# A change to a kernel

A Trainium2 kernel in raw Bass. Each change is traced through the code before it is run; then its result is given, and at the end why.

## The inputs

From the reference program:

~~~python
D_MODEL = 1024
BATCH = 1
SEQ = 1024
DEPTH = 1
DEC_BATCH = 8
DEC_SEQ = 8
PAST_LEN = 1024
PAGE_SIZE = 128
HEAD_DIM = 64
NSA_HEADS = 8
NSA_KV_HEADS = 2
NSA_GROUP = NSA_HEADS // NSA_KV_HEADS
CMP_BLOCK = 32
CMP_STRIDE = 16
CMP_HIDDEN = 2 * HEAD_DIM
SEL_BLOCK = 64
N_SELECT = 16
WINDOW = 512
FOX_HEADS = 8
N_BUCKETS = 32
MAX_DISTANCE = 128
D_FF = 2816
CONV_W = 3
PLE_DIM = 256
Q_BLOCK = 128
ALPHA = (2.0 * DEPTH) ** 0.25
BETA = (8.0 * DEPTH) ** -0.25
LN_EPS = 1e-5
NSA_Q_W = NSA_HEADS * HEAD_DIM
NSA_KV_W = NSA_KV_HEADS * HEAD_DIM
NSA_GATE_W = NSA_HEADS * 3
FOX_W = FOX_HEADS * HEAD_DIM
IN_SPLITS = (NSA_Q_W, 6 * NSA_KV_W, NSA_GATE_W, FOX_W, FOX_W, FOX_W, FOX_HEADS, D_MODEL, D_MODEL)
D_IN = sum(IN_SPLITS)
kernel_name = "hybrid_nsa_fox_decoder_step"
~~~

The reference program's inputs, by name, type and shape:

~~~text
x_prompt: float32 [1, 1024, 1024]
x_sample: float32 [8, 8, 1024]
p_prompt: float32 [1, 1, 1024, 256]
p_sample: float32 [1, 8, 8, 256]
cache_fox_kv: float32 [1, 80, 128, 2, 8, 64]
cache_fox_logf: float32 [1, 80, 128, 8]
cache_nsa_kv: float32 [1, 80, 128, 4, 2, 64]
state_nsa_win: float32 [1, 8, 512, 2, 2, 64]
state_ffn_conv: float32 [1, 8, 2, 2816]
page_table: int32 [8, 8]
w_in: float32 [1, 1024, 4896]
b_forget: float32 [1, 8]
nsa_cmp_pe: float32 [1, 2, 32, 64]
nsa_cmp_w1: float32 [1, 2, 32, 64, 128]
nsa_cmp_w2: float32 [1, 2, 128, 64]
rel_bias: float32 [32, 8]
w_branch_a: float32 [1, 512, 1024]
w_branch_b: float32 [1, 512, 1024]
w_out: float32 [1, 1024, 1024]
ln1_g: float32 [1, 1024]
ln1_b: float32 [1, 1024]
ln2_g: float32 [1, 1024]
ln2_b: float32 [1, 1024]
w_ffn_up: float32 [1, 1024, 2816]
w_ffn_gate: float32 [1, 1024, 2816]
ffn_conv_w: float32 [1, 3, 2816]
ffn_conv_b: float32 [1, 2816]
w_ffn_down: float32 [1, 2816, 1024]
w_ple: float32 [1, 256, 1024]
w_ple_gate: float32 [1, 1024, 1024]
~~~

## The kernel

This version passes the check below. Parts that the changes do not touch are left out, as marked.

~~~python
from contextlib import ExitStack
import concourse.bass as bass
from concourse import mybir
F32 = mybir.dt.float32
I32 = mybir.dt.int32
ALU = mybir.AluOpType
ACT = mybir.ActivationFunctionType
P = 128
D = 1024
KD = D // P
T = 1024
NREQ, TQ = 8, 8
PAST = 1024
PAGE = 128
NPAGE = PAST // PAGE
R = T + NREQ * TQ
NT = (R + P - 1) // P
RP = NT * P
NTP = T // P
HD = 64
NG, NKVH = 4, 2
FW = 512
CMP_N = (T - 32) // 16 + 1
# ... lines 24 to 26 left out
NFF = DFF // P
# ... lines 28 to 30 left out
SCALE = HD ** -0.5
# ... lines 32 to 34 left out
C_NQ, C_KV, C_FQ, C_FK = 0, 512, 1304, 1816
C_GA, C_GB = 2848, 3872
W_N = 1824
DIST0 = PAST + TQ - 1
NDIST = 1160
# ... lines 40 to 42 left out
CMP, SLC, WIN, FOX = 0, 1, 2, 3
def split(w, n=512):
    return [(s, min(n, w - s)) for s in range(0, w, n)]
class Core:
    def __init__(self, nc, dram, ctx):
        self.nc, self.dram, self.ctx, self.live = nc, dram, ctx, []
        self.ps = ctx.enter_context(nc.psum_tensor("ps", [P, 8, 512], F32))
        self.bank = self.ps[:].rearrange("p b n -> p (b n)")
    def sems(self, *names):
        new = [self.nc.alloc_semaphore(name=n) for n in names]
        self.live += new
        return new
# ... lines 55 to 58 left out
        return self.nc.dram_tensor(name, shape, F32, kind="Internal").ap()
# ... lines 60 to 70 left out
        self.w_rows = view(arena, 0, KD, W_N)
        self.fk = view(arena, 24064, FW)
        self.x_rows = view(arena, 25600, 2, D)
        self.kv4, self.win_gate = view(arena, 31744, 2, 512), view(arena, 32768, 2, 288)
        self.onehot, self.rev = view(arena, 0, 2 * NDIST, rows=33), view(arena, 2320, 2 * NDIST, rows=8)
        self.w1, self.w2, self.pe = view(arena, 4640, 2, 16, P), view(arena, 8736, 2, HD), view(arena, 8864, 2, 16)
        self.rawT, self.hid, self.raw = view(arena, 8896, 4, 8, 64), view(arena, 10944, 2, 2, CMP_N), view(arena, 11196, 4, 4, 2, HD)
        self.neg_c = view(arena, 13244, T, rows=8)
        self.table, self.bf, self.one = view(arena, 15616, 8, rows=33), view(arena, 15624, 8), view(arena, 15632, 1)
        self.logfT = view(arena, 25600, RP, rows=8)
        self.gate_steps = [view(arena, 26752 + NT * 8 * j, NT, 8) for j in range(6)]
        self.pe_sums = view(arena, 27184, 2, P)
        self.logf_pages, self.past = view(arena, 24576, NPAGE, NREQ * 8), view(arena, 32256, PAST + NREQ * TQ, rows=NREQ * 8)
        self.ff = view(arena, 33344, NT, 8)
# ... lines 85 to 87 left out
        self.fkT, self.fv = view(arena, 15872, 4, T), view(arena, 19968, NTP, FW)
        self.kcT, self.vc = view(arena, 24064, 64), view(arena, 24128, P, rows=64)
        self.nmax, self.sums = view(arena, 24256, 4, 2, 2), view(arena, 24272, 4, 2)
        self.bias_win = view(arena, 25088, 2, 2, WINDOW + P)
        self.keyT, self.v_slc, self.v_win = view(arena, 27648, 2, T), view(arena, 29696, NTP, P), view(arena, 30720, NTP, P)
# ... lines 93 to 95 left out
def query_weights(eng, keep, io, g):
    w_in = io["w_in"][0].rearrange("(k p) f -> p k f", p=P)
    for kvh in range(NKVH):
        c = C_NQ + kvh * NG * HD + g * HD
        eng.dma_start(query_place(keep, SLC, g)[:, :, kvh * HD:(kvh + 1) * HD], w_in[:, :, c:c + HD]).then_inc(keep.wn_in[g], 16)
    eng.dma_start(query_place(keep, FOX, g), w_in[:, :, C_FQ + g * P:C_FQ + (g + 1) * P]).then_inc(keep.wf_in[g], 16)
def slc_bias(eng, at, io, turn, there):
    for j in range(2):
        for half in range(2):
            eng.dma_start(at.bias_slc[:, half, j, :], bias_tile(io, half * NG + 2 * turn + j, False, P - T, P, T)).then_inc(there[j], 16)
PIECES = ((0, 512), (512, 800), (800, 1312), (1312, W_N))
def turn_blocks(nc, out, rows):
    m, n = rows.shape[0], rows.shape[1] // P
    for q in range(4):
        for z in range(m // 32):
            ins = nc.vector.transpose(out[q * 32:(q + 1) * 32, :, z * 32:(z + 1) * 32],
                                      rows[z * 32:(z + 1) * 32, :].rearrange("p (c w) -> p c w", c=n)[:, :, q * 32:(q + 1) * 32])
# ... lines 113 to 278 stand in the diff
def load_compressor(eng, io, cw, there):
    for kv in range(2):
        eng.dma_start(cw.w1[:, kv], io["nsa_cmp_w1"][0, kv].rearrange("(l two) d k -> (two d) l k", two=2)).then_inc(there, 16)
        eng.dma_start(cw.w2[:, kv], io["nsa_cmp_w2"][0, kv]).then_inc(there, 16)
        eng.dma_start(cw.pe[:, kv], io["nsa_cmp_pe"][0, kv].rearrange("(l two) d -> (two d) l", two=2), allow_slow_non_contiguous=True).then_inc(there, 16)
COMPRESSOR_DMAS = 6
def position_bias(pe, cw, out):
    for kv in range(2):
        mm = pe.matmul(out[:, kv:kv + 1], cw.pe_sums[:, kv, :], cw.one, start=True, stop=True)
    return mm
def hidden_layer(pe, cw, out):
    for kv in range(2):
        for l in range(16):
            mm = pe.matmul(out[:, kv * 2 * CMP_N:(kv + 1) * 2 * CMP_N].rearrange("p (h n) -> p h n", h=2),
                           cw.w1[:, kv, l, :], cw.rawT[:, 2 * kv:2 * kv + 2, l % 8, l // 8:l // 8 + CMP_N],
                           start=(l == 0), stop=(l == 15))
    return mm
def compressed_kv(pe, cw, out):
    for h in range(2):
        pe.matmul(out[h * HD:(h + 1) * HD, 0:CMP_N], cw.w2[:, 0, :], cw.hid[:, 0, h, :], start=True, stop=True)
# ... lines 299 to 306 stand in the diff
        z, neg_abs, e, ln, w, logf = at.gate_steps
        one, neg_c, table, onehot, rev, raw = at.one, at.neg_c, at.table, at.onehot, at.rev, at.raw
        nsa_ready, fox_ready, nsa_saved, fox_saved = k.sems("nsa_ready", "fox_ready", "nsa_saved", "fox_saved")
        keep.slc_in = k.sems("slc0_bias_in", "slc1_bias_in")
        (bias_in, z_done, act_done, dve_step, logf_done, logf_stored, logf_turned, logfT_done, table_set,
         table_ready, rev_done, rev_stored, toeplitz_done, sums_done, sums_stored, x_kept) = k.sems(
            "bias_in", "z_done", "act_done", "dve_step", "logf_done", "logf_stored", "logf_turned", "logfT_done",
            "table_set", "table_ready", "rev_done", "rev_stored", "toeplitz_done", "sums_done", "sums_stored", "x_kept")
        pe_weighted, = k.sems("pe_weighted")
        (cw_in, raw_in, pb_ready, pb_saved, raw_turned, rawT_a, rawT_b, hid_ready, hid_saved, kcvc_ready,
         kcvc_saved) = k.sems(
            "cw_in", "raw_in", "pb_ready", "pb_saved", "raw_turned", "rawT_a", "rawT_b", "hid_ready", "hid_saved",
            "kcvc_ready", "kcvc_saved")
        (pages_turned, past_a, past_b, new_in, past_set, past_stored, gates_stored) = k.sems(
            "logf_pages_turned", "past_a", "past_b", "new_logf_in", "past_set", "past_stored",
            "gates_stored")
        pieces = split(2 * NDIST, 464)
# ... lines 324 to 332 stand in the diff
                sp.wait_ge(keep.stored[z], 48 * ((NT + 1 - z) // 2))
            sp.wait_ge(keep.fk_stored, 16 * NT)
            src = io["o_nsa_kv"][0:T, 0:256].rearrange("(r q two) (c d) -> r two q c d", q=P, two=2, d=HD)
            for r in range(4):
                for par in range(2):
                    sp.dma_start(raw[:, r, :, par, :], src[r, par]).then_inc(raw_in, 16)
            sp.wait_ge(logf_done, 1)
            sp.dma_start(io["o_logf"].rearrange("(i p) h -> p i h", p=P), logf[:]).then_inc(logf_stored, 16)
            sp.dma_start(io["x_turned"], keep.xT[:].rearrange("p c n -> p (c n)")).then_inc(x_kept, 16)
            sp.wait_ge(act_done, 3)
            sp.dma_start(io["gate_rows"], keep.gates[0:64, NTP, :]).then_inc(gates_stored, 16)
            sp.wait_ge(logf_stored, 16)
            for b in range(NREQ):
                sp.dma_start(past[b * 8:(b + 1) * 8, PAST:PAST + TQ],
                             bass.AP(io["o_logf"].tensor, (T + b * TQ) * 8, [[1, 8], [8, TQ]]), allow_slow_non_contiguous=True).then_inc(new_in, 16)
            sp.wait_ge(toeplitz_done, 16 * 8)
            slc_bias(sp, at, io, 0, keep.slc_in)
            sp.wait_ge(sums_done, 1)
            sp.dma_start(io["neg_sums"], neg_c[:]).then_inc(sums_stored, 16)
            sp.wait_ge(past_set, 2)
            sp.dma_start(io["neg_past"], past[:]).then_inc(past_stored, 16)
            sp.wait_ge(sums_stored, 16)
            sp.wait_ge(x_kept, 16)
            sp.wait_ge(gates_stored, 16)
# ... lines 357 to 367 stand in the diff
                    pe.wait_ge(saved, g)
                for b, (t0, n) in enumerate(BLOCKS):
                    for c in range(KD):
                        mm = pe.matmul(ps[:, first + b, 0:n], query_place(keep, kind, g)[:, c, :], keep.xT[:, c, t0:t0 + n],
# ... lines 372 to 395 stand in the diff
            for s in range(0, NT, 4):
# ... lines 397 to 403 stand in the diff
            pe.wait_ge(logfT_done, 3)
            turn_raw(0)
# ... lines 406 to 412 stand in the diff
            turn_raw(2)
            nsa(2)
            pe.wait_ge(rawT_b, 1)
            turn_raw(3)
            fox(2)
# ... lines 418 to 437 stand in the diff
            nc.scalar.activation(ln[:], e[:], ACT.Ln, bias=1.0).then_inc(act_done, 1)
# ... lines 439 to 445 stand in the diff
            act.wait_ge(rev_stored, 16)
            for h in range(8):
                act.dma_start(io["bias_rows"][h], bass.AP(io["rev"].tensor, h * 2 * NDIST, [[0, P], [1, 2 * NDIST]])).then_inc(toeplitz_done, 16)
# ... lines 449 to 471 stand in the diff
                ins.then_inc(dve_step, 1)
# ... lines 473 to 481 stand in the diff
            nc.vector.tensor_scalar(neg_abs[:], z[:], -1.0, None, ALU.mult).then_inc(z_done, 1)
            dve.wait_ge(z_done, 2)
# ... lines 484 to 491 left out
            nc.vector.tensor_tensor(logf[:], z[:], w[:], ALU.subtract).then_inc(logf_done, 1)
# ... lines 493 to 498 left out
            for l in range(16):
                for kv in range(2):
                    acc, row, weight = at.pe_sums[:, kv, :], cw.w1[:, kv, l, :], cw.pe[:, kv, l:l + 1]
                    if l == 0:
                        step(nc.vector.tensor_scalar(acc, row, weight, None, ALU.mult))
                    elif (l, kv) != (15, 1):
                        step(nc.vector.scalar_tensor_tensor(out=acc, in0=row, scalar=weight, in1=acc, op0=ALU.mult, op1=ALU.add))
                    else:
# ... lines 507 to 520 stand in the diff
            nc.vector.tensor_tensor_scan(past[:, 0:PAST + TQ], one[0:NREQ * 8].broadcast_to([NREQ * 8, PAST + TQ]), past[:, 0:PAST + TQ], 0.0,
                                         ALU.mult, ALU.subtract).then_inc(past_set, 1)
            dve.wait_ge(past_set, 1)
# ... lines 524 to 531 stand in the diff
        self.g = 2 * turn + j
        done = self.done = turn * NTP + TILE_ORDER.index(i)
# ... lines 534 to 547 left out
        self.tiles = [(self.k0 // P + t, s, w) for t, (s, w) in enumerate(split(self.width, P))]
# ... lines 549 to 564 left out
def prompt_attention(k, keep, io):
    nc, ps, bank = k.nc, k.ps, k.bank
    with ExitStack() as local:
        at = keep.early
# ... lines 569 to 581 left out
        keep.cw_in, = k.sems("cw_in_r")
        keep.k_in = k.sems(*(f"k_pages{s}_in" for s in range(4)))
# ... lines 584 to 592 left out
        block = local.enter_context(nc.Block())
        @block.sync
        def _(sp):
# ... lines 596 to 622 left out
            keep.first_ids = {(0, r, p): sp.value_load(keep.page_ids[0:1, r * NPAGE + p:r * NPAGE + p + 1], min_val=0,
                                                       max_val=io["cache_fox_kv"].shape[1] - 1)
# ... lines 625 to 635 left out
        def _(pe):
            def scores(p):
# ... lines 638 to 641 left out
                for s, w in pieces:
                    cols = slice(p.k0 + s, p.k0 + s + w)
                    for half in range(2):
                        rows = slice(half * HD, (half + 1) * HD)
                        q = (keep.qfT if p.branch == FOX else keep.qT)[rows, p.g, p.i * P:(p.i + 1) * P]
                        if p.branch == FOX:
                            keys = keep.fkT[rows, p.g, cols]
                        elif p.branch == CMP:
                            keys = keep.kcT[rows, cols]
                        else:
                            keys = keep.keyT[rows, 0 if p.branch == SLC else 1, cols]
# ... lines 653 to 665 left out
            def weighted_values(p, part):
                last = len(p.tiles) - 1
                cut = (last + 2) // 2
                some = list(enumerate(p.tiles))[part * cut:(part + 1) * cut]
# ... lines 670 to 728 left out
        def _(dve):
            def logits(p):
# ... lines 731 to 737 left out
                for half in range(2):
                    dve.wait_ge(scores_ready, 2 * p.n + half + 1)
                    dst = probs_of(p, half)
                    low = nmax[:, p.n % 4, half, 0:1]
# ... lines 742 to 793 left out
        def _(act):
# ... lines 795 to 834 left out
        def _(pool):
            def set_diagonal(p):
                if p.i == FIRST_TILE:
                    pool.wait_ge(fox_in, 64 * p.turn + 64)
                if p.done % NTP >= 2:
                    pool.wait_ge(logits_done, 2 * pair_no(p.turn, TILE_ORDER[p.done % NTP - 2], FOX, 1) + 2)
                nc.gpsimd.tensor_tensor(diag_fox[:, p.done % 2], bias_fox[:, :, :, p.i * P:(p.i + 1) * P].rearrange("p h j n -> p (h j) n"),
                                        causal[:].rearrange("p (o n) -> p o n", o=1).broadcast_to([P, 4, P]),
                                        ALU.add).then_inc(diag_ready, 1)
            pool.wait_ge(mask_in, 16)
            for p in PAIRS:
                if p.branch == WIN and p.j == 0:
                    set_diagonal(p)
                pool.wait_ge(inverse_ready, p.n + 1)
                for half in range(2):
                    x = probs_of(p, half)
                    gate = 1.0 if p.branch == FOX else keep.gates[:, p.i, half * 12 + p.g * 3 + p.branch:half * 12 + p.g * 3 + p.branch + 1]
                    nc.gpsimd.tensor_scalar(x, x, sums[:, p.n % 4, half:half + 1], gate, ALU.mult, ALU.mult).then_inc(normed, 1)
# ... lines 853 to 862 left out
    return next(b for b, (t0, n) in enumerate(blocks) if t0 <= t < t0 + n)
class Layout:
    def __init__(self, keep, arena):
        early = [keep.qT[:].rearrange("p g r -> p (g r)"), keep.qfT[:].rearrange("p g r -> p (g r)")]
# ... lines 867 to 959 left out
        self.engine = [e for _, _, e in self.order]
# ... lines 961 to 965 left out
        xT = keep.xT[:].rearrange("p c n -> p (c n)")
# ... lines 967 to 981 left out
        at = cut(arena)
        self.w1, self.w2 = at(2, 16, P), at(2, HD)
        self.raw = at(2, 4, 2, 384)
        self.v_slc = at(2, NPAGE, P)
# ... lines 986 to 989 left out
        self.kcT, self.vc = at(2, 64), at(2, P)
# ... lines 991 to 997 left out
        self.pages = at(4, 2, FW, to=25088)
# ... lines 999 to 1001 left out
        self.same, self.o_nsa = at(P), at(P)
# ... lines 1003 to 1005 left out
        at = cut(xT)
# ... lines 1007 to 1012 left out
    for kv in range(2):
# ... lines 1014 to 1021 left out
    w_in = io["w_in"][0].rearrange("(k p) f -> p k f", p=P)
# ... lines 1023 to 1030 left out
    nc, ps, bank = k.nc, k.ps, k.bank
# ... lines 1032 to 1035 left out
    at, ahead = RequestLayout(keep, arena), Layout(keep, arena)
    cache_pages = io["cache_fox_kv"].shape[1]
    over = [s for s in k.live if s not in (keep.cw_in, *keep.k_in)]
    cw_in, k_in, v_in = keep.cw_in, keep.k_in, k.sems(*(f"v_pages{s}_in" for s in range(4)))
    (raw_in, slc_v_in, win_in, neg_c_in, const_in, bias_in, filled_in) = k.sems(
        "raw_in_r", "slc_v_in", "win_in", "neg_c_in", "const_in_r", "bias_in_r", "filled_in")
# ... lines 1042 to 1132 left out
            def queries(n):
                for r in range(2):
                    tok = slice(T + (2 * n + r) * TQ, T + (2 * n + r + 1) * TQ)
                    for h in range(2):
                        rows = slice(h * HD, (h + 1) * HD)
                        nc.gpsimd.tensor_copy(at.q_fox[rows, n % 2, r, :].rearrange("p (c x) -> p c x", c=4)[:, :, h * 8:h * 8 + 8],
                                              keep.qfT[rows, :, tok]).then_inc(queries_ready, 1)
                        nc.gpsimd.tensor_copy(at.q_nsa[rows, n % 2, r, h * 32:(h + 1) * 32].rearrange("p (g t) -> p g t", t=TQ),
                                              keep.qT[rows, :, tok]).then_inc(queries_ready, 1)
                pool.wait_ge(queries_ready, 8 * n + 8)
# ... lines 1143 to 1642 left out
def trunk(k, keep, io, arena, x_back, m_there):
    nc, ps, bank = k.nc, k.ps, k.bank
    x = keep.xT
    with ExitStack() as local:
        def sb(name, shape):
            return local.enter_context(nc.sbuf_tensor(name, shape, F32))
        at = Layout(keep, arena)
# ... lines 1650 to 1680 left out
        block = local.enter_context(nc.Block())
# ... lines 1682 to 1904 left out
        def _(act):
# ... lines 1906 to 1909 left out
            def scale(i, gain, shift, turned, saved):
# ... lines 1911 to 2001 left out
        def _(dve):
# ... lines 2003 to 2122 left out
        def _(pool):
# ... lines 2124 to 2191 left out
def hybrid_nsa_fox_step(nc, io):
    with ExitStack() as ctx:
        k = Core(nc, io, ctx)
        keep = Keep()
# ... lines 2196 to 2203 left out
        def sb(stack, name, shape):
            return stack.enter_context(nc.sbuf_tensor(name, shape, F32))
        keep.ident = sb(ctx, "ident", [P, P])
        keep.gates = sb(ctx, "gates", [P, NT, 24])
        keep.xT = sb(ctx, "xT", [P, KD, RP])
        keep.qT = sb(ctx, "qT", [P, NG, R])
        keep.qfT = sb(ctx, "qfT", [P, 4, R])
        keep.newT = sb(ctx, "newT", [P, 6, NREQ * TQ])
        keep.v_new = sb(ctx, "v_new", [64, FW + 2 * P])
        keep.gates_r = sb(ctx, "gates_r", [P, NREQ // 2, 3])
        keep.cmp_bias = sb(ctx, "cmp_bias", [P, 2])
        keep.page_ids = ctx.enter_context(nc.sbuf_tensor("page_ids", [1, NREQ * NPAGE], I32))
        arena = keep.arena = sb(ctx, "arena", [P, ARENA])
# ... lines 2217 to 2224 stand in the diff
        request_attention(k, keep, io, arena, x_back, m_there)
        trunk(k, keep, io, arena, x_back, m_there)
def shape_constants():
# ... lines 2228 to 2234 left out
    onehot = np.zeros((33, 2, NDIST), np.float32)
# ... lines 2236 to 2238 left out
        onehot[row, w, np.arange(NDIST)] = 1.0
    ident = np.eye(P, dtype=np.float32)
# ... lines 2241 to 2247 left out
    same = ((row[:, None] // 32 == row[None, :] // 32) & (row[:, None] % 8 == row[None, :] % 8)).astype(np.float32)
    spread = (np.arange(8)[:, None] == row[None, :] // 8).astype(np.float32)
    block = np.broadcast_to(np.arange(16, dtype=np.float32), (64, 16)).copy()
# ... lines 2251 to 2271 left out
    for name, shape in _OUTS:
# ... lines 2273 to 2285 left out
~~~

## The check

Each version is built for the chip and then run in the instruction-level simulator with its race detector on. The run must end, and the outputs must be finite and agree with the reference within bounds. A version can fail by a data race, a semaphore race, a deadlock, NaN or inf, wrong values, a read of memory that it has not written, or a refusal by the build. The simulator fills memory that was never written with NaN and refuses most reads of bytes that still belong to an earlier tile.

## Change 1, to the kernel above

~~~diff
--- before.py
+++ after.py
@@ -113,166 +113,161 @@
     return ins
 def project_rows(k, keep, io):
     nc, ps, bank = k.nc, k.ps, k.bank
-    with ExitStack() as local:
-        at = keep.early
-        w_rows, x_rows, kv4, win_gate, fk = at.w_rows, at.x_rows, at.kv4, at.win_gate, at.fk
-        keep.wn_in, keep.wf_in = k.sems(*(f"wn{g}_in" for g in range(NG))), k.sems(*(f"wf{g}_in" for g in range(NG)))
-        kv4_in = k.sems(*(f"w_kv4_{c}_in" for c in range(KD)))
-        weights_in = [None, *k.sems("w_win_in", "w_fk_in", "w_fv_in")]
-        x_in = k.sems("x0_in", "x1_in")
-        stored = k.sems("rows0_stored", "rows1_stored")
-        (const_in, padded, x_turned, first_a, first_b, x_saved, kv4_ready, win_ready, fk_ready, fv_ready, kv4_staged, win_staged,
-         fk_staged, fv_staged, pool_copied, fk_stored, fk_saved, keys_saved) = k.sems(
-            "const_in", "padded", "x_turned", "x_first_a", "x_first_b", "x_saved", "kv4_ready", "win_ready", "fk_ready", "fv_ready",
-            "kv4_staged", "win_staged", "fk_staged", "fv_staged", "pool_copied", "fk_stored", "fk_saved", "keys_saved")
-        w_in = io["w_in"][0].rearrange("(k p) f -> p k f", p=P)
-        keep.stored, keep.fk_stored = stored, fk_stored
-        ids_in, keep.pages_in = k.sems("ids_in", "logf_pages_in")
-        cache_pages = io["cache_fox_logf"].shape[1]
-        pages = [(b, p) for b in range(NREQ) for p in range(NPAGE)]
-        tiles = [(i * P, min(P, R - i * P)) for i in range(NT)]
-        block = local.enter_context(nc.Block())
-        @block.sync
-        def _(sp):
-            def load(i):
-                t0, m = tiles[i]
-                sp.dma_start(x_rows[0:m, i % 2, :], io["x_all"][t0:t0 + m, :]).then_inc(x_in[i % 2], 16)
-            def forget_pages(some):
-                for b, p in some:
-                    page = sp.value_load(keep.page_ids[0:1, b * NPAGE + p:b * NPAGE + p + 1], min_val=0, max_val=cache_pages - 1)
-                    sp.dma_start(keep.early.logf_pages[:, p, b * 8:(b + 1) * 8],
-                                 io["cache_fox_logf"][0, bass.ds(page, 1)].rearrange("o t h -> (o t) h")).then_inc(keep.pages_in, 16)
-            sp.dma_start(keep.ident[:], io["c_ident"]).then_inc(const_in, 16)
-            load(0)
+    at = keep.early
+    w_rows, x_rows, kv4, win_gate, fk = at.w_rows, at.x_rows, at.kv4, at.win_gate, at.fk
+    keep.wn_in, keep.wf_in = k.sems(*(f"wn{g}_in" for g in range(NG))), k.sems(*(f"wf{g}_in" for g in range(NG)))
+    kv4_in = k.sems(*(f"w_kv4_{c}_in" for c in range(KD)))
+    weights_in = [None, *k.sems("w_win_in", "w_fk_in", "w_fv_in")]
+    x_in = k.sems("x0_in", "x1_in")
+    stored = k.sems("rows0_stored", "rows1_stored")
+    (const_in, padded, x_turned, first_a, first_b, x_saved, kv4_ready, win_ready, fk_ready, fv_ready, kv4_staged, win_staged,
+     fk_staged, fv_staged, pool_copied, fk_stored, fk_saved, keys_saved) = k.sems(
+        "const_in", "padded", "x_turned", "x_first_a", "x_first_b", "x_saved", "kv4_ready", "win_ready", "fk_ready", "fv_ready",
+        "kv4_staged", "win_staged", "fk_staged", "fv_staged", "pool_copied", "fk_stored", "fk_saved", "keys_saved")
+    w_in = io["w_in"][0].rearrange("(k p) f -> p k f", p=P)
+    keep.stored, keep.fk_stored = stored, fk_stored
+    keep.rows_staged, keep.rows_multiplied, keep.pool_copied = (kv4_staged, win_staged, fk_staged, fv_staged), fv_ready, pool_copied
+    ids_in, keep.pages_in = k.sems("ids_in", "logf_pages_in")
+    cache_pages = io["cache_fox_logf"].shape[1]
+    pages = [(b, p) for b in range(NREQ) for p in range(NPAGE)]
+    tiles = [(i * P, min(P, R - i * P)) for i in range(NT)]
+    def rows_sync(sp):
+        def load(i):
+            t0, m = tiles[i]
+            sp.dma_start(x_rows[0:m, i % 2, :], io["x_all"][t0:t0 + m, :]).then_inc(x_in[i % 2], 16)
+        def forget_pages(some):
+            for b, p in some:
+                page = sp.value_load(keep.page_ids[0:1, b * NPAGE + p:b * NPAGE + p + 1], min_val=0, max_val=cache_pages - 1)
+                sp.dma_start(keep.early.logf_pages[:, p, b * 8:(b + 1) * 8],
+                             io["cache_fox_logf"][0, bass.ds(page, 1)].rearrange("o t h -> (o t) h")).then_inc(keep.pages_in, 16)
+        sp.dma_start(keep.ident[:], io["c_ident"]).then_inc(const_in, 16)
+        load(0)
+        for c in range(KD):
+            sp.dma_start(w_rows[:, c, 0:512], w_in[:, c, C_KV:C_KV + 512]).then_inc(kv4_in[c], 16)
+        load(1)
+        sp.dma_start(keep.page_ids[:], bass.AP(io["page_table"].tensor, 0, [[NREQ * NPAGE, 1], [1, NREQ * NPAGE]])).then_inc(ids_in, 16)
+        for n, (a, c, w) in ((1, (512, C_KV + 512, 280)), (2, (800, C_FK, FW)), (3, (1312, C_FK + FW, FW))):
+            sp.dma_start(w_rows[:, :, a:a + w], w_in[:, :, c:c + w]).then_inc(weights_in[n], 16)
+            if n == 1:
+                sp.dma_start(w_rows[:, :, 792:800], w_in[:, :, C_FK + 2 * FW:C_FK + 2 * FW + 8]).then_inc(weights_in[n], 16)
+        for i, (t0, m) in enumerate(tiles):
+            rows = slice(t0, t0 + m)
+            sp.wait_ge(kv4_staged, i + 1)
+            sp.dma_start(io["o_nsa_kv"][rows, :], kv4[0:m, i % 2, :]).then_inc(stored[i % 2], 16)
+            sp.wait_ge(win_staged, i + 1)
+            sp.dma_start(io["o_win_rows"][rows, :], win_gate[0:m, i % 2, 0:256]).then_inc(stored[i % 2], 16)
+            sp.wait_ge(fk_staged, i + 1)
+            sp.dma_start(io["o_fox_kv"][rows, 0:FW], fk[0:m, :]).then_inc(fk_stored, 16)
+            if i + 2 < NT:
+                if i == 0:
+                    sp.wait_ge(x_turned, 2)
+                else:
+                    sp.wait_ge(x_saved, i)
+                load(i + 2)
+            sp.wait_ge(fv_staged, i + 1)
+            sp.dma_start(io["o_fox_kv"][rows, FW:2 * FW], keep.fv[0:m, i, :] if i < NTP else keep.v_new[0:m, 0:FW]).then_inc(stored[i % 2], 16)
+            if 1 <= i <= NG:
+                query_weights(sp, keep, io, i - 1)
+            if i == 1:
+                sp.wait_ge(ids_in, 16)
+            if i >= 1:
+                forget_pages(pages[10 * (i - 1):10 * i])
+    def rows_tensor(pe):
+        def bank_of(i, n):
+            return 4 * (i % 2) + n
+        def piece(i, n):
+            t0, m = tiles[i]
+            a, b = PIECES[n]
             for c in range(KD):
-                sp.dma_start(w_rows[:, c, 0:512], w_in[:, c, C_KV:C_KV + 512]).then_inc(kv4_in[c], 16)
-            load(1)
-            sp.dma_start(keep.page_ids[:], bass.AP(io["page_table"].tensor, 0, [[NREQ * NPAGE, 1], [1, NREQ * NPAGE]])).then_inc(ids_in, 16)
-            for n, (a, c, w) in ((1, (512, C_KV + 512, 280)), (2, (800, C_FK, FW)), (3, (1312, C_FK + FW, FW))):
-                sp.dma_start(w_rows[:, :, a:a + w], w_in[:, :, c:c + w]).then_inc(weights_in[n], 16)
-                if n == 1:
-                    sp.dma_start(w_rows[:, :, 792:800], w_in[:, :, C_FK + 2 * FW:C_FK + 2 * FW + 8]).then_inc(weights_in[n], 16)
-            for i, (t0, m) in enumerate(tiles):
-                rows = slice(t0, t0 + m)
-                sp.wait_ge(kv4_staged, i + 1)
-                sp.dma_start(io["o_nsa_kv"][rows, :], kv4[0:m, i % 2, :]).then_inc(stored[i % 2], 16)
-                sp.wait_ge(win_staged, i + 1)
-                sp.dma_start(io["o_win_rows"][rows, :], win_gate[0:m, i % 2, 0:256]).then_inc(stored[i % 2], 16)
-                sp.wait_ge(fk_staged, i + 1)
-                sp.dma_start(io["o_fox_kv"][rows, 0:FW], fk[0:m, :]).then_inc(fk_stored, 16)
-                if i + 2 < NT:
-                    if i == 0:
-                        sp.wait_ge(x_turned, 2)
-                    else:
-                        sp.wait_ge(x_saved, i)
-                    load(i + 2)
-                sp.wait_ge(fv_staged, i + 1)
-                sp.dma_start(io["o_fox_kv"][rows, FW:2 * FW], keep.fv[0:m, i, :] if i < NTP else keep.v_new[0:m, 0:FW]).then_inc(stored[i % 2], 16)
-                if 1 <= i <= NG:
-                    query_weights(sp, keep, io, i - 1)
-                if i == 2:
-                    sp.wait_ge(ids_in, 16)
-                if i >= 2:
-                    forget_pages(pages[10 * (i - 2):10 * (i - 1)])
-        @block.tensor
-        def _(pe):
-            def bank_of(i, n):
-                return 4 * (i % 2) + n
-            def piece(i, n):
-                t0, m = tiles[i]
-                a, b = PIECES[n]
-                for c in range(KD):
-                    if i == 0 and n == 0:
-                        pe.wait_ge(kv4_in[c], 16)
-                    mm = pe.matmul(ps[:, bank_of(i, n), 0:b - a], keep.xT[:, c, t0:t0 + m], w_rows[:, c, a:b],
+                if i == 0 and n == 0:
+                    pe.wait_ge(kv4_in[c], 16)
+                mm = pe.matmul(ps[:, bank_of(i, n), 0:b - a], keep.xT[:, c, t0:t0 + m], w_rows[:, c, a:b],
+                               start=(c == 0), stop=(c == KD - 1))
+            mm.then_inc((kv4_ready, win_ready, fk_ready, fv_ready)[n], 1)
+        def two_pieces(i, low, high):
+            t0, m = tiles[i]
+            for c in range(KD):
+                for n, q in ((low, 0), (high, HD)):
+                    a, b = PIECES[n]
+                    mm = pe.matmul(ps[q:q + m, bank_of(i, n), 0:b - a], keep.xT[:, c, t0:t0 + m], w_rows[:, c, a:b],
                                    start=(c == 0), stop=(c == KD - 1))
-                mm.then_inc((kv4_ready, win_ready, fk_ready, fv_ready)[n], 1)
-            def two_pieces(i, low, high):
-                t0, m = tiles[i]
-                for c in range(KD):
-                    for n, q in ((low, 0), (high, HD)):
-                        a, b = PIECES[n]
-                        mm = pe.matmul(ps[q:q + m, bank_of(i, n), 0:b - a], keep.xT[:, c, t0:t0 + m], w_rows[:, c, a:b],
-                                       start=(c == 0), stop=(c == KD - 1))
-                        if c == KD - 1:
-                            mm.then_inc((kv4_ready, win_ready, fk_ready, fv_ready)[n], 1)
-            pe.wait_ge(const_in, 16)
-            pe.wait_ge(x_in[0], 16)
-            for h in range(2):
-                for j in range(4):
-                    c = 4 * h + j
-                    mm = pe.transpose(ps[:, 6 + h, j * P:(j + 1) * P], x_rows[:, 0, c * P:(c + 1) * P], keep.ident[:])
-                mm.then_inc(x_turned, 1)
-            for i, (t0, m) in enumerate(tiles):
-                if i == 0:
-                    pe.wait_ge(first_a, 1)
-                    pe.wait_ge(first_b, 1)
-                else:
-                    pe.wait_ge(x_saved, i)
-                if i >= 2:
-                    pe.wait_ge(kv4_staged, i - 1)
-                    pe.wait_ge(win_staged, i - 1)
-                    pe.wait_ge(fk_staged, i - 1)
-                    pe.wait_ge(fv_staged, i - 1)
-                if m == P:
-                    for n in range(4):
-                        if i == 0 and n:
-                            pe.wait_ge(weights_in[n], 32 if n == 1 else 16)
-                        piece(i, n)
-                else:
-                    two_pieces(i, 0, 2)
-                    two_pieces(i, 1, 3)
-        @block.scalar
-        def _(act):
-            act.wait_ge(x_turned, 1)
-            nc.scalar.copy(keep.xT[:, 0:4, 0:P], ps[:, 6, :].rearrange("p (c n) -> p c n", c=4)).then_inc(first_a, 1)
-            for i, (t0, m) in enumerate(tiles):
-                b = 4 * (i % 2)
-                if i >= 2:
-                    act.wait_ge(stored[i % 2], 48 * (i // 2))
-                    act.wait_ge(pool_copied, 4 * (i - 1))
-                    act.wait_ge(keys_saved, i - 1)
-                act.wait_ge(kv4_ready, i + 1)
-                nc.scalar.copy(kv4[0:m, i % 2, :], ps[0:m, b, :]).then_inc(kv4_staged, 1)
-                act.wait_ge(win_ready, i + 1)
-                nc.scalar.copy(win_gate[0:m, i % 2, :], ps[0:m, b + 1, 0:288]).then_inc(win_staged, 1)
-        @block.vector
-        def _(dve):
-            dve.wait_ge(x_turned, 2)
-            nc.vector.tensor_copy(keep.xT[:, 4:8, 0:P], ps[:, 7, :].rearrange("p (c n) -> p c n", c=4)).then_inc(first_b, 1)
-            for i, (t0, m) in enumerate(tiles):
-                q, b = 0 if m == P else HD, 4 * (i % 2)
-                if i + 1 < NT:
-                    t1, m1 = tiles[i + 1]
-                    dve.wait_ge(x_in[(i + 1) % 2], 16 * ((i + 1) // 2 + 1))
-                    turn_blocks(nc, keep.xT[:, :, t1:t1 + m1], x_rows[0:m1, (i + 1) % 2, :]).then_inc(x_saved, 1)
-                if i:
-                    dve.wait_ge(fk_stored, 16 * i)
-                dve.wait_ge(fk_ready, i + 1)
-                nc.vector.tensor_copy(fk[0:m, :], ps[q:q + m, b + 2, :]).then_inc(fk_staged, 1)
-                dve.wait_ge(fv_ready, i + 1)
-                nc.vector.tensor_copy(keep.fv[0:m, i, :] if i < NTP else keep.v_new[0:m, 0:FW], ps[q:q + m, b + 3, :]).then_inc(fv_staged, 1)
-                dve.wait_ge(fk_staged, i + 1)
-                turn_blocks(nc, keep.fkT[:, :, t0:t0 + m] if i < NTP else keep.newT[:, 0:4, :], fk[0:m, :]).then_inc(fk_saved, 1)
-                dve.wait_ge(kv4_staged, i + 1)
-                dve.wait_ge(win_staged, i + 1)
-                keys = keep.keyT[:, :, t0:t0 + m] if i < NTP else keep.newT[:, 4:6, :]
-                turn_blocks(nc, keys[:, 0:1, :], kv4[0:m, i % 2, 256:384])
-                turn_blocks(nc, keys[:, 1:2, :], win_gate[0:m, i % 2, 0:P]).then_inc(keys_saved, 1)
-                dve.wait_ge(fk_saved, i + 1)
-        @block.gpsimd
-        def _(pool):
-            nc.gpsimd.memset(keep.xT[:, :, R:RP], 0.0).then_inc(padded, 1)
-            nc.gpsimd.memset(keep.ff[:, NT - 1, :], 0.0).then_inc(padded, 1)
-            nc.gpsimd.memset(keep.gates[:, NT - 1, :], 0.0).then_inc(padded, 1)
-            pool.wait_ge(padded, 3)
-            for i, (t0, m) in enumerate(tiles):
-                pool.wait_ge(kv4_staged, i + 1)
-                nc.gpsimd.tensor_copy(keep.v_slc[0:m, i, :] if i < NTP else keep.v_new[0:m, FW:FW + P], kv4[0:m, i % 2, 384:512]).then_inc(pool_copied, 1)
-                pool.wait_ge(win_staged, i + 1)
-                nc.gpsimd.tensor_copy(keep.v_win[0:m, i, :] if i < NTP else keep.v_new[0:m, FW + P:FW + 2 * P], win_gate[0:m, i % 2, P:2 * P]).then_inc(pool_copied, 1)
-                nc.gpsimd.tensor_copy(keep.gates[0:m, i, :], win_gate[0:m, i % 2, 256:280]).then_inc(pool_copied, 1)
-                nc.gpsimd.tensor_copy(keep.ff[0:m, i, :], win_gate[0:m, i % 2, 280:288]).then_inc(pool_copied, 1)
+                    if c == KD - 1:
+                        mm.then_inc((kv4_ready, win_ready, fk_ready, fv_ready)[n], 1)
+        pe.wait_ge(const_in, 16)
+        pe.wait_ge(x_in[0], 16)
+        for h in range(2):
+            for j in range(4):
+                c = 4 * h + j
+                mm = pe.transpose(ps[:, 6 + h, j * P:(j + 1) * P], x_rows[:, 0, c * P:(c + 1) * P], keep.ident[:])
+            mm.then_inc(x_turned, 1)
+        for i, (t0, m) in enumerate(tiles):
+            if i == 0:
+                pe.wait_ge(first_a, 1)
+                pe.wait_ge(first_b, 1)
+            else:
+                pe.wait_ge(x_saved, i)
+            if i >= 2:
+                pe.wait_ge(kv4_staged, i - 1)
+                pe.wait_ge(win_staged, i - 1)
+                pe.wait_ge(fk_staged, i - 1)
+                pe.wait_ge(fv_staged, i - 1)
+            if m == P:
+                for n in range(4):
+                    if i == 0 and n:
+                        pe.wait_ge(weights_in[n], 32 if n == 1 else 16)
+                    piece(i, n)
+            else:
+                two_pieces(i, 0, 2)
+                two_pieces(i, 1, 3)
+    def rows_scalar(act):
+        act.wait_ge(x_turned, 1)
+        nc.scalar.copy(keep.xT[:, 0:4, 0:P], ps[:, 6, :].rearrange("p (c n) -> p c n", c=4)).then_inc(first_a, 1)
+        for i, (t0, m) in enumerate(tiles):
+            b = 4 * (i % 2)
+            if i >= 2:
+                act.wait_ge(stored[i % 2], 48 * (i // 2))
+                act.wait_ge(pool_copied, 4 * (i - 1))
+                act.wait_ge(keys_saved, i - 1)
+            act.wait_ge(kv4_ready, i + 1)
+            nc.scalar.copy(kv4[0:m, i % 2, :], ps[0:m, b, :]).then_inc(kv4_staged, 1)
+            act.wait_ge(win_ready, i + 1)
+            nc.scalar.copy(win_gate[0:m, i % 2, :], ps[0:m, b + 1, 0:288]).then_inc(win_staged, 1)
+    def rows_vector(dve):
+        dve.wait_ge(x_turned, 2)
+        nc.vector.tensor_copy(keep.xT[:, 4:8, 0:P], ps[:, 7, :].rearrange("p (c n) -> p c n", c=4)).then_inc(first_b, 1)
+        for i, (t0, m) in enumerate(tiles):
+            q, b = 0 if m == P else HD, 4 * (i % 2)
+            if i + 1 < NT:
+                t1, m1 = tiles[i + 1]
+                dve.wait_ge(x_in[(i + 1) % 2], 16 * ((i + 1) // 2 + 1))
+                turn_blocks(nc, keep.xT[:, :, t1:t1 + m1], x_rows[0:m1, (i + 1) % 2, :]).then_inc(x_saved, 1)
+            if i:
+                dve.wait_ge(fk_stored, 16 * i)
+            dve.wait_ge(fk_ready, i + 1)
+            nc.vector.tensor_copy(fk[0:m, :], ps[q:q + m, b + 2, :]).then_inc(fk_staged, 1)
+            dve.wait_ge(fv_ready, i + 1)
+            nc.vector.tensor_copy(keep.fv[0:m, i, :] if i < NTP else keep.v_new[0:m, 0:FW], ps[q:q + m, b + 3, :]).then_inc(fv_staged, 1)
+            dve.wait_ge(fk_staged, i + 1)
+            turn_blocks(nc, keep.fkT[:, :, t0:t0 + m] if i < NTP else keep.newT[:, 0:4, :], fk[0:m, :]).then_inc(fk_saved, 1)
+            dve.wait_ge(kv4_staged, i + 1)
+            dve.wait_ge(win_staged, i + 1)
+            keys = keep.keyT[:, :, t0:t0 + m] if i < NTP else keep.newT[:, 4:6, :]
+            turn_blocks(nc, keys[:, 0:1, :], kv4[0:m, i % 2, 256:384])
+            turn_blocks(nc, keys[:, 1:2, :], win_gate[0:m, i % 2, 0:P]).then_inc(keys_saved, 1)
+            dve.wait_ge(fk_saved, i + 1)
+    def rows_gpsimd(pool):
+        nc.gpsimd.memset(keep.xT[:, :, R:RP], 0.0).then_inc(padded, 1)
+        nc.gpsimd.memset(keep.ff[:, NT - 1, :], 0.0).then_inc(padded, 1)
+        nc.gpsimd.memset(keep.gates[:, NT - 1, :], 0.0).then_inc(padded, 1)
+        pool.wait_ge(padded, 3)
+        for i, (t0, m) in enumerate(tiles):
+            pool.wait_ge(kv4_staged, i + 1)
+            nc.gpsimd.tensor_copy(keep.v_slc[0:m, i, :] if i < NTP else keep.v_new[0:m, FW:FW + P], kv4[0:m, i % 2, 384:512]).then_inc(pool_copied, 1)
+            pool.wait_ge(win_staged, i + 1)
+            nc.gpsimd.tensor_copy(keep.v_win[0:m, i, :] if i < NTP else keep.v_new[0:m, FW + P:FW + 2 * P], win_gate[0:m, i % 2, P:2 * P]).then_inc(pool_copied, 1)
+            nc.gpsimd.tensor_copy(keep.gates[0:m, i, :], win_gate[0:m, i % 2, 256:280]).then_inc(pool_copied, 1)
+            nc.gpsimd.tensor_copy(keep.ff[0:m, i, :], win_gate[0:m, i % 2, 280:288]).then_inc(pool_copied, 1)
+    return rows_sync, rows_tensor, rows_scalar, rows_vector, rows_gpsimd
 def bias_tile(io, h, masked, first, rows, width):
     row = io["bias_rows"][h if isinstance(h, int) else bass.ds(h, 1)]
     return bass.AP(row.tensor, row.offset + (NDIST if masked else 0) + DIST0 + first, [[2 * NDIST - 1, rows], [1, width]])
@@ -299,8 +294,10 @@
     for h in range(2):
         mm = pe.matmul(out[0:CMP_N, HD + h * HD:HD + (h + 1) * HD], cw.hid[:, 1, h, :], cw.w2[:, 1, :], start=True, stop=True)
     return mm
-def prepare_prompt(k, keep, io):
+def prepare_prompt(k, keep, io, rows):
     nc, ps, bank = k.nc, k.ps, k.bank
+    rows_sync, rows_tensor, rows_scalar, rows_vector, rows_gpsimd = rows
+    LOW, HIGH = 0, 7
     with ExitStack() as local:
         cw = at = keep.early
         bf, logfT, logf_pages, past = at.bf, at.logfT, at.logf_pages, at.past
@@ -324,9 +321,11 @@
         block = local.enter_context(nc.Block())
         @block.sync
         def _(sp):
+            rows_sync(sp)
             bf_row = io["b_forget"]
             sp.dma_start(bf[:], bass.AP(bf_row.tensor, 0, [[0, P], [1, 8]])).then_inc(bias_in, 16)
             sp.dma_start(table[0:32, :], io["rel_bias"]).then_inc(bias_in, 16)
+            sp.wait_ge(keep.rows_multiplied, NT)
             sp.dma_start(onehot[:], io["c_onehot"]).then_inc(bias_in, 16)
             load_compressor(sp, io, cw, cw_in)
             for z in range(2):
@@ -357,11 +356,14 @@
             sp.wait_ge(past_stored, 16)
         @block.gpsimd
         def _(pool):
+            rows_gpsimd(pool)
+            pool.wait_ge(keep.pool_copied, 4 * NT)
             nc.gpsimd.memset(table[32:33, :], NEG).then_inc(table_set, 1)
             pool.wait_ge(table_set, 1)
             nc.gpsimd.memset(one[:], 1.0).then_inc(table_set, 1)
         @block.tensor
         def _(pe):
+            rows_tensor(pe)
             def queries(g, first, kind, there, ready, saved):
                 pe.wait_ge(there, 32 if kind == SLC else 16)
                 if g:
@@ -372,24 +374,28 @@
                                        start=(c == 0), stop=(c == KD - 1))
                 mm.then_inc(ready, 1)
             def nsa(g):
-                queries(g, 0, SLC, keep.wn_in[g], nsa_ready, nsa_saved)
+                queries(g, 4, SLC, keep.wn_in[g], nsa_ready, nsa_saved)
             def fox(g):
-                queries(g, 3, FOX, keep.wf_in[g], fox_ready, fox_saved)
+                queries(g, 1, FOX, keep.wf_in[g], fox_ready, fox_saved)
             def turn_raw(c):
                 for r in range(4):
-                    mm = pe.transpose(ps[:, 7 - c % 2, r * P:(r + 1) * P], raw[:, r, c].rearrange("p t d -> p (t d)"), keep.ident[:])
+                    mm = pe.transpose(ps[:, (HIGH, LOW)[c % 2], r * P:(r + 1) * P], raw[:, r, c].rearrange("p t d -> p (t d)"), keep.ident[:])
                 mm.then_inc(raw_turned, 1)
             def turn_logf(half, b):
                 for j in range(4):
                     mm = pe.transpose(ps[0:NREQ * 8, b, j * P:(j + 1) * P], logf_pages[:, 4 * half + j, :], keep.ident[:])
                 mm.then_inc(pages_turned, 1)
+            for staged in keep.rows_staged:
+                pe.wait_ge(staged, NT - 1)
             nsa(0)
             pe.wait_ge(bias_in, 48)
+            for staged in keep.rows_staged:
+                pe.wait_ge(staged, NT)
             pe.wait_ge(table_set, 2)
             for n, (s, w_) in enumerate(pieces):
                 if n >= 2:
                     pe.wait_ge(rev_done, n - 1)
-                pe.matmul(ps[0:8, 6 + n % 2, 0:w_], table[:], onehot[:, s:s + w_], start=True, stop=True).then_inc(table_ready, 1)
+                pe.matmul(ps[0:8, (LOW, HIGH)[n % 2], 0:w_], table[:], onehot[:, s:s + w_], start=True, stop=True).then_inc(table_ready, 1)
             fox(0)
             pe.wait_ge(logf_done, 1)
             pe.wait_ge(rev_done, 5)
@@ -397,7 +403,7 @@
                 if s == 8:
                     pe.wait_ge(logfT_done, 1)
                 for i in range(s, min(s + 4, NT)):
-                    mm = pe.transpose(ps[0:8, 7 - s // 4 % 2, (i - s) * P:(i - s + 1) * P], logf[:, i, :], keep.ident[:])
+                    mm = pe.transpose(ps[0:8, (HIGH, LOW)[s // 4 % 2], (i - s) * P:(i - s + 1) * P], logf[:, i, :], keep.ident[:])
                 mm.then_inc(logf_turned, 1)
             nsa(1)
             pe.wait_ge(raw_in, 16 * 8)
@@ -406,7 +412,7 @@
             fox(1)
             pe.wait_ge(pe_weighted, 1)
             pe.wait_ge(logfT_done, 2)
-            position_bias(pe, cw, ps[:, 6, :]).then_inc(pb_ready, 1)
+            position_bias(pe, cw, ps[:, LOW, :]).then_inc(pb_ready, 1)
             pe.wait_ge(pb_saved, 1)
             turn_raw(1)
             pe.wait_ge(rawT_a, 1)
@@ -418,20 +424,21 @@
             pe.wait_ge(rawT_a, 2)
             pe.wait_ge(rawT_b, 2)
             pe.wait_ge(keep.pages_in, 16 * NREQ * NPAGE)
-            turn_logf(0, 6)
+            turn_logf(0, LOW)
             pe.wait_ge(cw_in, 16 * COMPRESSOR_DMAS)
-            hidden_layer(pe, cw, ps[:, 7, :]).then_inc(hid_ready, 1)
+            hidden_layer(pe, cw, ps[:, HIGH, :]).then_inc(hid_ready, 1)
             pe.wait_ge(past_a, 1)
-            turn_logf(1, 6)
+            turn_logf(1, LOW)
             nsa(3)
             pe.wait_ge(hid_saved, 2)
-            compressed_kv(pe, cw, ps[:, 7, :]).then_inc(kcvc_ready, 1)
+            compressed_kv(pe, cw, ps[:, HIGH, :]).then_inc(kcvc_ready, 1)
         @block.scalar
         def _(act):
+            rows_scalar(act)
             def save(g):
                 act.wait_ge(nsa_ready, g + 1)
-                nc.scalar.activation(keep.qT[:, g, 0:726].rearrange("p (b n) -> p b n", b=2), ps[:, 0:2, 0:363], ACT.Copy, scale=SCALE)
-                nc.scalar.activation(keep.qT[:, g, 726:R], ps[:, 2, 0:R - 726], ACT.Copy, scale=SCALE).then_inc(nsa_saved, 1)
+                nc.scalar.activation(keep.qT[:, g, 0:726].rearrange("p (b n) -> p b n", b=2), ps[:, 4:6, 0:363], ACT.Copy, scale=SCALE)
+                nc.scalar.activation(keep.qT[:, g, 726:R], ps[:, 6, 0:R - 726], ACT.Copy, scale=SCALE).then_inc(nsa_saved, 1)
             act.wait_ge(z_done, 3)
             nc.scalar.activation(e[:], neg_abs[:], ACT.Exp).then_inc(act_done, 1)
             act.wait_ge(act_done, 1)
@@ -439,7 +446,7 @@
             nc.scalar.activation(keep.gates[:], keep.gates[:], ACT.Sigmoid).then_inc(act_done, 1)
             for n, (s, w_) in enumerate(pieces):
                 act.wait_ge(table_ready, n + 1)
-                nc.scalar.copy(rev[:, s:s + w_], ps[0:8, 6 + n % 2, 0:w_]).then_inc(rev_done, 1)
+                nc.scalar.copy(rev[:, s:s + w_], ps[0:8, (LOW, HIGH)[n % 2], 0:w_]).then_inc(rev_done, 1)
             act.wait_ge(rev_done, len(pieces))
             act.dma_start(io["rev"], rev[:]).then_inc(rev_stored, 16)
             save(0)
@@ -449,23 +456,24 @@
             for s in range(0, NT, 4):
                 m = min(4, NT - s)
                 act.wait_ge(logf_turned, s // 4 + 1)
-                nc.scalar.copy(logfT[:, s * P:(s + m) * P], ps[0:8, 7 - s // 4 % 2, 0:m * P]).then_inc(logfT_done, 1)
+                nc.scalar.copy(logfT[:, s * P:(s + m) * P], ps[0:8, (HIGH, LOW)[s // 4 % 2], 0:m * P]).then_inc(logfT_done, 1)
             save(1)
             for c in (0, 2):
                 act.wait_ge(raw_turned, c + 1)
-                nc.scalar.copy(cw.rawT[:, c], ps[:, 7, :].rearrange("p (m f) -> p f m", f=8)).then_inc(rawT_a, 1)
+                nc.scalar.copy(cw.rawT[:, c], ps[:, HIGH, :].rearrange("p (m f) -> p f m", f=8)).then_inc(rawT_a, 1)
             save(2)
             act.wait_ge(pages_turned, 1)
-            nc.scalar.copy(past[:, 0:512], ps[0:NREQ * 8, 6, :]).then_inc(past_a, 1)
+            nc.scalar.copy(past[:, 0:512], ps[0:NREQ * 8, LOW, :]).then_inc(past_a, 1)
             act.wait_ge(hid_ready, 1)
             act.wait_ge(pb_saved, 1)
             for kv in range(2):
                 nc.scalar.activation(cw.hid[:, kv].rearrange("p h n -> p (h n)"),
-                                     ps[:, 7, kv * 2 * CMP_N:(kv + 1) * 2 * CMP_N], ACT.Gelu_apprx_tanh,
+                                     ps[:, HIGH, kv * 2 * CMP_N:(kv + 1) * 2 * CMP_N], ACT.Gelu_apprx_tanh,
                                      bias=keep.cmp_bias[:, kv:kv + 1]).then_inc(hid_saved, 1)
             save(3)
         @block.vector
         def _(dve):
+            rows_vector(dve)
             n = [0]
             def step(ins):
                 n[0] += 1
@@ -473,9 +481,10 @@
                 dve.wait_ge(dve_step, n[0])
             def save(g):
                 dve.wait_ge(fox_ready, g + 1)
-                nc.vector.tensor_scalar(keep.qfT[:, g, 0:726].rearrange("p (b n) -> p b n", b=2), ps[:, 3:5, 0:363], SCALE, None, ALU.mult)
-                nc.vector.tensor_scalar(keep.qfT[:, g, 726:R], ps[:, 5, 0:R - 726], SCALE, None, ALU.mult).then_inc(fox_saved, 1)
+                nc.vector.tensor_scalar(keep.qfT[:, g, 0:726].rearrange("p (b n) -> p b n", b=2), ps[:, 1:3, 0:363], SCALE, None, ALU.mult)
+                nc.vector.tensor_scalar(keep.qfT[:, g, 726:R], ps[:, 3, 0:R - 726], SCALE, None, ALU.mult).then_inc(fox_saved, 1)
             dve.wait_ge(bias_in, 48)
+            dve.wait_ge(keep.pool_copied, 4 * NT)
             nc.vector.tensor_tensor(z[:], keep.ff[:], bf[:].rearrange("p (o h) -> p o h", o=1).broadcast_to([P, NT, 8]),
                                     ALU.add).then_inc(z_done, 1)
             dve.wait_ge(z_done, 1)
@@ -507,14 +516,14 @@
                         nc.vector.scalar_tensor_tensor(out=acc, in0=row, scalar=weight, in1=acc, op0=ALU.mult,
                                                        op1=ALU.add).then_inc(pe_weighted, 1)
             dve.wait_ge(pb_ready, 1)
-            nc.vector.tensor_copy(keep.cmp_bias[:], ps[:, 6, 0:2]).then_inc(pb_saved, 1)
+            nc.vector.tensor_copy(keep.cmp_bias[:], ps[:, LOW, 0:2]).then_inc(pb_saved, 1)
             save(1)
             for c in (1, 3):
                 dve.wait_ge(raw_turned, c + 1)
-                nc.vector.tensor_copy(cw.rawT[:, c], ps[:, 6, :].rearrange("p (m f) -> p f m", f=8)).then_inc(rawT_b, 1)
+                nc.vector.tensor_copy(cw.rawT[:, c], ps[:, LOW, :].rearrange("p (m f) -> p f m", f=8)).then_inc(rawT_b, 1)
             save(2)
             dve.wait_ge(pages_turned, 2)
-            nc.vector.tensor_copy(past[:, 512:PAST], ps[0:NREQ * 8, 6, :]).then_inc(past_b, 1)
+            nc.vector.tensor_copy(past[:, 512:PAST], ps[0:NREQ * 8, LOW, :]).then_inc(past_b, 1)
             dve.wait_ge(past_a, 1)
             dve.wait_ge(past_b, 1)
             dve.wait_ge(new_in, 16 * NREQ)
@@ -524,8 +533,8 @@
             nc.vector.tensor_copy(past[:, PAST + TQ:].rearrange("p (b t) -> p b t", t=TQ),
                                   past[:, PAST:PAST + TQ].rearrange("p (o t) -> p o t", o=1).broadcast_to([NREQ * 8, NREQ - 1, TQ])).then_inc(past_set, 1)
             dve.wait_ge(kcvc_ready, 1)
-            nc.vector.tensor_copy(keep.kcT[:, 0:CMP_N], ps[:, 7, 0:CMP_N]).then_inc(kcvc_saved, 1)
-            nc.vector.tensor_copy(keep.vc[0:CMP_N, :], ps[0:CMP_N, 7, HD:HD + P]).then_inc(kcvc_saved, 1)
+            nc.vector.tensor_copy(keep.kcT[:, 0:CMP_N], ps[:, HIGH, 0:CMP_N]).then_inc(kcvc_saved, 1)
+            nc.vector.tensor_copy(keep.vc[0:CMP_N, :], ps[0:CMP_N, HIGH, HD:HD + P]).then_inc(kcvc_saved, 1)
 class Pair:
     def __init__(self, n, turn, i, branch, j):
         self.n, self.turn, self.i, self.branch, self.j = n, turn, i, branch, j
@@ -2217,8 +2226,8 @@
         at = keep.early = EarlyLayout(arena)
         keep.fkT, keep.keyT, keep.v_slc, keep.v_win, keep.fv, keep.ff = at.fkT, at.keyT, at.v_slc, at.v_win, at.fv, at.ff
         keep.kcT, keep.vc = at.kcT, at.vc
-        project_rows(k, keep, io)
-        prepare_prompt(k, keep, io)
+        rows = project_rows(k, keep, io)
+        prepare_prompt(k, keep, io, rows)
         prompt_attention(k, keep, io)
         x_back = [nc.alloc_semaphore(name=f"x_back{half}") for half in range(2)]
         m_there = [nc.alloc_semaphore(name=f"merge_w{e}_in") for e in range(2)]
~~~

### Trace

1. Hunks in order.
   - `project_rows` loses its `ExitStack` and block and returns five functions. It publishes `keep.rows_staged`, `keep.rows_multiplied` (`fv_ready`) and `keep.pool_copied`. `forget_pages` starts at `i == 1`.
   - `prepare_prompt` takes `rows` and sets `LOW, HIGH = 0, 7`.
   - Sync runs `rows_sync` first and waits for `rows_multiplied` before the `onehot` DMA.
   - Pool runs `rows_gpsimd` first, then waits for `pool_copied`.
   - PE runs `rows_tensor` first, gains staged waits at NT-1 and NT, moves nsa to banks 4-6 and fox to 1-3, and maps scratch 6/7 to 0/7.
   - ScalarE and VectorE readers follow the same bank map, and VectorE gains a `pool_copied` wait.
   - The caller passes `rows`.

2. What did the removed block end order? All row-phase compute came before all preparation work. NT is 9: tiles 0..7 have 128 rows, tile 8 has 64. Each overlap in the arena needs its own chain.

3. Arena offsets in fp32 elements:
   - `w_rows` 0..14592, `fk` 24064..24576, `x_rows` 25600..27648 (slot 1 from 26624).
   - `kv4` 31744..32768, `win_gate` 32768..33344, `ff` 33344..33416.
   - Preparation: `onehot` 0..2320, `rev` 2320..4640, `w1`/`w2`/`pe` 4640..8896, `rawT` 8896..10944, `raw` 11196..13244, `neg_c` 13244..14268.
   - `table`/`bf`/`one` 15616..15633, `logfT` 25600..26752, gate steps 26752..27184, `pe_sums` 27184..27440, `past` 32256..33344, `kcT`/`vc` 24064..24256, `logf_pages` 24576..25088.

4. Can `onehot` or `w1` land while PE still reads `w_rows`? `sp.wait_ge(keep.rows_multiplied, NT)` needs `fv_ready` = 9. Tile 8 runs `two_pieces(i, 0, 2)` and then `two_pieces(i, 1, 3)`. The ninth increment sits on piece 3 at c=7, the last matmul of all. The Trainium skill's TensorE page says matmuls complete in program order, so 9 means all of `w_rows` has been read. The `raw` loads follow on the same queue.

5. The `bf` and `table` DMAs precede that wait. They write 15616..15632, past `w_rows` at 14592 and below `fkT` at 15872, so no printed row-phase buffer is touched. Pool's `table[32:33]` is a different partition from `table[0:32]`.

6. `rev` is written by ScalarE after `table_ready`. PE reaches that after `bias_in` 48, which is exactly three DMAs, the last issued after the wait of step 4. `rawT` is written after `raw_turned`, which needs `raw_in` 128. Both lie behind the last row matmul.

7. `x_rows` against gate steps: VectorE's `z` at 26752 is in slot 1. The last slot-1 tile is 7, whose DMA VectorE awaited at i=6 (`x_in[1]`, 64) and then turned. `x_saved` 8 precedes PE's tile 8, and VectorE waits `fk_ready` 9. Thus the reads are finished before `z`, before ScalarE's `e` (through `z_done` 3), and before `logfT` (through `logf_turned`). `pe_sums` is written by VectorE later still. PE's own read of slot 0 ended at `x_turned` 2.

8. `past` against `kv4` slot 1 and `win_gate`:
   - The first writer is the `new_in` DMA at 33280..33288, which is `win_gate` slot 1 columns 224..232.
   - Tile 7's readers there are the `o_win_rows` store and Pool's `v_win` copy.
   - Sync has waited `keep.stored[1]` at 48*4 = 192, all of its stores, and `keep.stored[0]` at 240.
   - Pool's copies are counted by `pool_copied` 36, awaited by VectorE before `z`, and sync waits `logf_done`. The DMA is therefore ordered after both.
   - ScalarE's `past[:, 0:512]` comes after `pages_turned`. PE got there after `raw_in` (after `stored`) and `logf_done`.
   - VectorE's own key turns of tile 8 read `win_gate` slot 0. The next writer of those bytes is VectorE itself, much later, with many intervening waits.

9. `kcT`/`vc` overwrite `fk`. Sync waits `fk_stored` at 144 before issuing `raw`, and `kcvc_ready` descends from `raw_in`. VectorE's own turn of `fk` is closed by `dve.wait_ge(fk_saved, i + 1)`.

10. Non-arena data:
    - `keep.ff` and `keep.gates` are written by Pool. VectorE waits `pool_copied` 36 before `z`, and ScalarE's sigmoid follows `z_done` 3.
    - The padding memsets precede `pool.wait_ge(padded, 3)`, so they are covered too.
    - The `x_turned` DRAM store of `xT` comes after `logf_done`. That implies the padding columns, every `x_saved`, and `first_a`/`first_b` through PE.
    - Query matmuls need `xT` up to 1088; PE waited `x_saved` 8.

11. PSUM handover. Tile 7 uses banks 4..7 and tile 8 uses 0..3. Before `nsa(0)` all four staged semaphores reach 8, so tile 7's banks are evacuated, and nsa writes 4-6. ScalarE and VectorE may still be reading tile 8 in banks 0..3: no bank is shared. The table matmuls use banks 0 and 7 after all four reach 9, and `fox(0)` uses 1..3 later. No collision arises.

12. Bank map on both sides:
    - Table pieces n=0..4 alternate 0,7,0,7,0 in PE and in `rev`'s copy.
    - logf groups s=0,4,8 use 7,0,7 in both, with `logfT_done` 1 before s=8 and `rev_done` 5 before the first.
    - `turn_raw` c=0,2 uses 7 (ScalarE), c=1,3 uses 0 (VectorE). Position bias and both page turns use 0; hidden layer and compressed output use 7. Readers match.
    - Query saves read 4:6 plus 6 (ScalarE) and 1:3 plus 3 (VectorE), matching first=4 and first=1. With 363-column blocks the last is 362 wide.
    - Scratch never meets a query bank, as before.

13. Does the earlier `forget_pages` break anything? i=1..8 gives slices starting 0,10,...,70; 60:70 yields the last four pages and 70:80 is empty. All 64 are issued, and `pages_in` ends at 1024, the awaited total. `ids_in` is awaited at i=1, before the first `value_load`. `logf_pages` begins at 24576, exactly where `fk` ends, and ends below `x_rows`.

14. Deadlock? Sync's wait for `fv_ready` 9 depends on PE rows, which need loads issued earlier by sync. PE's `nsa(0)` needs weights from i=1, then `bias_in`, which needs only `fv_ready`. VectorE's `z` needs `bias_in` and Pool's 36 copies, and Pool waits only on ScalarE staging. ScalarE's `z_done` wait comes after its staging. No cycle appears.

15. Names: the closures still see `tiles`, `pages` and their semaphores after return; `nc.vector` calls run inside the matching block function. The location of `query_place` and `bias_slc` and lines 493-498 are left out. The query-weight DMAs keep their issue point, and `bias_slc` is issued after `logf_done` and `toeplitz_done`.

16. No fault was found. The riskiest accesses are the `onehot` and compressor DMAs over live `w_rows`, closed by `sp.wait_ge(keep.rows_multiplied, NT)`, and `nsa(0)` beside tile 8's evacuation, closed by the NT-1 staged waits. The forecast is a pass, with some risk left in the unprinted placements.

Verdict before the run: it passes the check (chance of passing: 87 in 100).

### Result

The version passed the check.

## Why change 1 passed

A near version failed with a data race:

~~~text
RaceCondition: Serialization hazard (Pool instruction with Q7 core 2 writing SBUF partitions 32-47 then Pool instruction with Q7 core 0 writing SBUF partitions 32-47): the earlier instruction is Pool instruction #43 and engine Pool is only synchronized with Pool instructions through #35 when the current instruction issues; two Q7 cores both reading, or both writing, the same 16 SBUF partitions at the same time can corrupt data and hang the Pool engine (seen on trn2 hardware). Make the Pool engine wait for the earlier instruction's completion before it issues the current one.
Earlier instruction:
[cut]
~~~

From that version to this one:

~~~diff
--- before.py
+++ after.py
@@ -358,4 +358,5 @@
         def _(pool):
             rows_gpsimd(pool)
+            pool.wait_ge(keep.pool_copied, 4 * NT)
             nc.gpsimd.memset(table[32:33, :], NEG).then_inc(table_set, 1)
             pool.wait_ge(table_set, 1)
~~~

The easiest place to break is the seam in the gpsimd stream. `rows_gpsimd` ends with copies such as `keep.ff[0:m, i, :]`, which start at partition 0; for tile 8, with 64 rows, core 2 serves partitions 32-47. Next comes `nc.gpsimd.memset(table[32:33, :], NEG)`. Its operand starts at partition 32, so core 0 serves partitions 32-47. The bytes are disjoint; the cores differ on one group of 16 partitions.

The Trainium skill's GPSIMD page says consecutive Pool instructions are no barrier between Q7 cores. The deciding rule, two cores writing the same 16 partitions, comes from the message.

`pool.wait_ge(keep.pool_copied, 4 * NT)` waits for 36 increments, one from each of four copies in nine tiles, so every copy has completed before the memset issues. Without that one line, the near version was refused: core 2 in #43, then core 0, with Pool synchronized only through #35. Instruction #43 is likely one of the last copies; the message prints no operand.

The next crossing, from `table[32:33]` to `one[:]`, is closed by `pool.wait_ge(table_set, 1)`. In the kernel before the change, the memset stood in a later `nc.Block()` than the copies, and that boundary separated them.

On a chip. No chip run of this version is shown, and a pass in the simulator leaves that open.

The trace in hindsight. The forecast was right. Steps 4 to 9 and 11 closed the arena and PSUM overlaps, but no step closed the Pool risk. Step 1 lists the `pool_copied` wait, and step 5 notes only that `table[32:33]` is a different partition from `table[0:32]`; which core serves it was never asked. Step 16 names other accesses as riskiest.

Step 14 is false in "Pool waits only on ScalarE staging": Pool also waits for `padded` 3, `pool_copied` 36 and `table_set` 1, all its own increments. Step 14 is also false in "`bias_in`, which needs only `fv_ready`": its three DMAs are issued after `rows_sync`, so they also need every wait in it, among them all four staged semaphores at 9. No cycle follows from either.

The other recounted totals hold: 36 copies, 1024 for `pages_in`, 144 for `fk_stored`, 240 and 192 for `stored`. Step 15 left `query_place`, `bias_slc` and lines 493-498 unseen; the pass settles those doubts for the simulator.

To carry over. When two blocks are joined into one stream per engine, compare the start partitions of the Pool instructions on either side of the seam.
